# A change to a kernel

A Trainium2 kernel in Tile for eight cores. Each change is traced through the code before it is run; then its result is given, and at the end why.

## The inputs

From the reference program:

~~~python
D_MODEL = 1024
BATCH = 1
SEQ = 256
DEPTH = 2
GRID_W = 64
HEAD_DIM = 64
A_Q_HEADS = 8
A_KV_HEADS = 2
ROPE_THETA = 10000.0
Q_BLOCK = 128
B_HEADS = 4
WIN_R = 8
WIN_C = 16
C_HEADS = 4
CONV_K = 5
GDN_CHUNK = 64
N_EXPERTS = 32
N_GROUPS = 8
TOP_K = 2
D_EXPERT = 512
DN_ALPHA = (2 * DEPTH) ** 0.25
DN_BETA = (8 * DEPTH) ** -0.25
A_Q_W = A_Q_HEADS * HEAD_DIM
A_KV_W = A_KV_HEADS * HEAD_DIM
B_W = B_HEADS * HEAD_DIM
C_W = C_HEADS * HEAD_DIM
IN_SPLITS = (A_Q_W, A_KV_W, A_KV_W,
             B_W, B_W, B_W,
             C_W, C_W, C_W, C_W,
             C_HEADS, C_HEADS, C_HEADS, C_HEADS,
             3 * D_MODEL)
IN_VALUE_BLOCKS = (2, 5, 8)
D_IN = sum(IN_SPLITS)
kernel_name = "hybrid_gqa_natten_gdn_moe_deepnorm"
F32 = jnp.float32
~~~

The reference program's inputs, by name, type and shape, before any split over the cores:

~~~text
x: bfloat16 [1, 256, 1024]
ln0_g: bfloat16 [1024]
ln0_b: bfloat16 [1024]
w_in: bfloat16 [2, 1024, 5648]
q_norm_g: bfloat16 [2, 64]
k_norm_g: bfloat16 [2, 64]
na_rpb: bfloat16 [2, 4, 15, 31]
conv_w: bfloat16 [2, 5, 768]
A_log: bfloat16 [2, 2, 4]
dt_bias: bfloat16 [2, 2, 4]
gdn_norm_g: bfloat16 [2, 64]
w_branch_a: bfloat16 [2, 512, 1024]
w_branch_b: bfloat16 [2, 256, 1024]
w_branch_c: bfloat16 [2, 256, 1024]
w_out: bfloat16 [2, 1024, 1024]
ln1_g: bfloat16 [2, 1024]
ln1_b: bfloat16 [2, 1024]
w_router: bfloat16 [1024, 32]
router_bias: bfloat16 [32]
w1: bfloat16 [2, 32, 1024, 512]
w3: bfloat16 [2, 32, 1024, 512]
w2: bfloat16 [2, 32, 512, 1024]
ln2_g: bfloat16 [2, 1024]
ln2_b: bfloat16 [2, 1024]
~~~

## The kernel

This version passes the check below. Parts that the changes do not touch are left out, as marked.

~~~python
from contextlib import ExitStack
import numpy as np
import concourse.bass as bass
from concourse import mybir
F32 = mybir.dt.float32
F32R = mybir.dt.float32r
BF = mybir.dt.bfloat16
ACT = mybir.ActivationFunctionType
ALU = mybir.AluOpType
AX = mybir.AxisListType
MUL, ADD, SUB, MAX, MIN, EQ, GE, GT = (
    ALU.mult, ALU.add, ALU.subtract, ALU.max, ALU.min, ALU.is_equal, ALU.is_ge, ALU.is_gt,
)
ALPHA = 4.0 ** 0.25
NEG = -1.0e30
CAP = 64
GROUPS = [list(range(8))]
DUMP = None
NOSYNC = mybir.DependencyInfo(mybir.DependencyClass.NoSync, mybir.DependencyReason.DATA)
SYNC = mybir.DependencyInfo(mybir.DependencyClass.Sync, mybir.DependencyReason.DATA)
def input_shard_spec():
    all8 = ("core_a", "core_b", "hbm")
    return {
        "x": (None, all8, None),
        "na_rpb": (None, ("core_a", "core_b"), None, None),
        "A_log": (None, "hbm", ("core_a", "core_b")),
        "dt_bias": (None, "hbm", ("core_a", "core_b")),
        "w1": (None, all8, None, None),
        "w3": (None, all8, None, None),
        "w2": (None, all8, None, None),
    }
def _pack(c):
    offs, cols, o = {}, [], 0
    for k, v in c.items():
        v = np.asarray(v, np.float32)
        offs[k] = (o, v.shape[-1])
        o += v.shape[-1]
        cols.append(v)
    return offs, np.ascontiguousarray(np.concatenate(cols, -1))
def _consts():
# ... lines 41 to 73 left out
    c["rev"] = rev
    return a, b, _pack(c)
def _percore():
    p = np.arange(128)
    blk = (p[:, None] // 64) == (p[None, :] // 64)
    out = []
    for r in range(8):
        d = r % 2
        c = {}
        aft = (p[None, :] > p[:, None]) if d == 0 else (p[None, :] < p[:, None])
        bef = (p[None, :] < p[:, None]) if d == 0 else (p[None, :] > p[:, None])
        eq = np.eye(128, dtype=bool)
        c["ublk"] = blk & (aft | eq)
# ... lines 87 to 93 left out
        for t in range(2):
            for pp in range(128):
                ch = 2 * t + pp // 64
                sm[pp, t, ch if d == 0 else 3 - ch] = 1
        c["smask"] = sm.reshape(128, 8)
        c["nfg"] = np.broadcast_to(np.array([[-1.0, 0.0]] if d == 0 else [[0.0, -1.0]]), (128, 2))
        c["f0"] = np.full((128, 1), 1.0 if d == 0 else 0.0)
        c["f1"] = np.full((128, 1), 0.0 if d == 0 else 1.0)
        lo = p < 64
        hm = (lo == ((r // 2) % 2 == 0))[:, None].astype(np.float32)
# ... lines 104 to 108 left out
    offs = _pack(out[0])[0]
    return offs, np.stack([_pack(c)[1] for c in out])
def kernel(tc, ins, outs):
    nc = tc.nc
    V, S, G, PE = nc.vector, nc.scalar, nc.gpsimd, nc.tensor
    dbg = {}
    with ExitStack() as st:
        cp = st.enter_context(tc.tile_pool(name="cp", bufs=1))
        wp = st.enter_context(tc.tile_pool(name="wp", bufs=1))
        ep = st.enter_context(tc.tile_pool(name="ep", bufs=8))
        wk = st.enter_context(tc.tile_pool(name="wk", bufs=1))
# ... lines 120 to 122 left out
        PB = {"mix": {"g": 3, "a": 2, "b": 1, "m": 2}, "moe": {"w": 4, "o": 2, "m": 2}}
        def PS(tag="m", dt=F32, kind=[None]):
            cnt[0] += 1
            return ppool[0].tile([128, 512 if dt != BF else 1024], dt, tag=tag, bufs=PB[phase[0]][tag], name=f"ps{tag}{cnt[0]}")
        phase = ["mix"]
        def T(shape, tag, dt=F32, pool=None):
            cnt[0] += 1
            return (pool or cur[0]).tile(shape, dt, tag=tag, name=f"{tag}_{cnt[0]}")
        def dump(n, ap):
            if DUMP is not None and (DUMP is True or n in DUMP):
                if ap.dtype == F32R:
                    ap = ap.bitcast(F32)
                d = nc.dram_tensor("dbg_" + n, list(ap.shape), ap.dtype)
                nc.sync.dma_start(out=d[:], in_=ap)
                dbg[n] = "dbg_" + n
        def mm(out, lhsT, rhs, start, stop, **kw):
            return PE.matmul(out, lhsT=lhsT, rhs=rhs, start=start, stop=stop, **kw)
        def f32(ap):
            return ap.bitcast(F32) if ap.dtype == F32R else ap
        gate = [None]
        def ldma(out, in_, eng=None):
            i = (eng or nc.sync).dma_start(out=out, in_=in_)
            if gate[0] is not None:
                tc.add_manual_dep(i.ins, gate[0].ins.name, SYNC, reason="load behind exchange")
            return i
        S.preload_act_table_set("natural_log_exp_and_others")
        pid = nc.sync.partition_id()
        pid_pe = nc.tensor.partition_id()
        pid2 = pid // 2
        pid4 = pid // 4
        podd = (pid + 1) % 2
        w_in = ins["w_in"]
        def load_in(l):
            W = {}
            wi = w_in[l].rearrange("(k p) n -> p k n", p=128)
            wc = T([128, 8, 194], "wc", BF, wp)
# ... lines 159 to 163 left out
            cw = T([5, 192], "cw", BF, wp)
            ldma(cw[:].rearrange("t (j c) -> t j c", j=3), ins["conv_w"][l].rearrange("t (j c) -> t j c", j=3)[:, :, bass.ds(pid2 * 64, 64)])
            sc = T([128, 2], "sc", BF, wp)
            ldma(sc[:, 0:1], ins["A_log"][l, 0, 0:1].partition_broadcast(128), eng)
            ldma(sc[:, 1:2], ins["dt_bias"][l, 0, 0:1].partition_broadcast(128), eng)
            W.update(wc=wc, w16=w16, cw=cw, sc=sc)
            return W
        def load_in2(l, W):
            wi = w_in[l].rearrange("(k p) n -> p k n", p=128)
            wqt = T([128, 8, 6, 64], "wq", BF, wp)
            ldma(wqt[:, :, 0, :], wi[:, :, bass.ds(pid * 64, 64)])
            if l == 0:
                gate[0] = agmark[0]
            for j in range(2):
                ldma(wqt[:, :, 2 * j + 1, :], wi[:, :, bass.ds(pid2 * 64 + (768 + 256 * j), 64)])
            if l == 0:
                gate[0] = None
            ldma(wqt[:, :, 2, :], wi[:, :, bass.ds(pid4 * 64 + 512, 64)])
            ldma(wqt[:, :, 4, :], wi[:, :, bass.ds(pid4 * 64 + 640, 64)])
            ldma(wqt[:, :, 5, :], wi[:, :, bass.ds(pid2 * 64 + 1280, 64)])
            wqf = wqt[:].rearrange("p k s c -> p k (s c)")
            wq, wt = wqf[:, :, 0:256], wqf[:, :, 256:384]
            qgb = T([64, 2], f"qgb{l}", BF, cp)
            eng = G if l == 0 else None
            ldma(qgb[:, 0:1], ins["q_norm_g"][l].rearrange("(p o) -> p o", o=1), eng)
            ldma(qgb[:, 1:2], ins["k_norm_g"][l].rearrange("(p o) -> p o", o=1), eng)
            ggb = T([128, 1], f"ggb{l}", BF, cp)
            for q in range(2):
                ldma(ggb[q * 64:q * 64 + 64, :], ins["gdn_norm_g"][l].rearrange("(p o) -> p o", o=1), eng)
            wg = T([128, 8, 384], "wg", BF, wp)
            for j in range(3):
                ldma(wg[:, :, j * 128:(j + 1) * 128], wi[:, :, bass.ds(pid * 128 + (2576 + 1024 * j), 128)])
# ... lines 196 to 198 left out
        def load_rpb(l, W):
            hk = T([64, 5, 64], "hk", BF, wp)
            rap = ins["na_rpb"][l, 0, bass.ds(podd * 2 + 4, 5), :]
            ldma(hk[:], bass.AP(rap.tensor, rap.offset - 48, [[1, 64], [31, 5], [1, 64]]))
            W["hk"] = hk
        def load_br(l):
            wbr = T([128, 8, 1024], "wbr", BF, wp)
            ldma(wbr[:, 0:4, :], ins["w_branch_a"][l].rearrange("(h p) n -> p h n", p=128))
            ldma(wbr[:, 4:6, :], ins["w_branch_b"][l].rearrange("(h p) n -> p h n", p=128))
            ldma(wbr[:, 6:8, :], ins["w_branch_c"][l].rearrange("(h p) n -> p h n", p=128))
            wo = T([128, 8, 1024], "wo", BF, wp)
            ldma(wo[:], ins["w_out"][l].rearrange("(k p) n -> p k n", p=128))
            return wbr, wo
        def load_ew(l, i):
            e, j = i // 3, i % 3
            if j < 2:
                a = T([128, 8, 512], "ew", BF, ep)
            else:
                a = T([128, 4, 1024], "ew", BF, ep)
            ldma(a[:], ins[("w1", "w3", "w2")[j]][l, e].rearrange("(k p) n -> p k n", p=128))
            return a
        (oa_, ca), (ob_, cb_), (oc_, cc_b) = _consts()
        xs = T([32, 1024], "xs", BF, cp)
        ldma(xs[:], ins["x"][0])
        import ml_dtypes
        ctb = T([128, cc_b.shape[1]], "ctb", BF, cp)
        ldma(ctb[:], nc.inline_tensor(cc_b.astype(ml_dtypes.bfloat16), name="ctb")[:])
        vr = T([16, 128], "vr", BF, cp)
        vr1 = T([64, 128], "vr1", BF, cp)
        ldma(vr[0:8, :], ins["ln0_g"].rearrange("(k p) -> k p", p=128))
        ldma(vr[8:16, :], ins["ln0_b"].rearrange("(k p) -> k p", p=128))
        W0 = {}
        cta = T([128, ca.shape[1]], "cta", F32, cp)
        ldma(cta[:], nc.inline_tensor(ca, name="cta")[:])
        W0.update(load_in(0))
        offp, pc_np = _percore()
        pct = T([128, pc_np.shape[2]], "pct", F32, cp)
        pcd = nc.inline_tensor(pc_np, name="pctab")
        ldma(pct[:], pcd[bass.ds(pid, 1), :, :].rearrange("a p f -> p (a f)"))
        wr = T([128, 8, 32], "wr", BF, cp)
        rb = T([128, 32], "rb", BF, cp)
        ctt = T([128, cb_.shape[1]], "ctt", F32, cp)
        K = {}
        K.update({k: cta[:, o:o + n] for k, (o, n) in oa_.items()})
        K.update({k: ctt[:, o:o + n] for k, (o, n) in ob_.items()})
        K.update({k: pct[:, o:o + n] for k, (o, n) in offp.items()})
        identb = ctb[:, 0:128]
        ustrb = ctb[:, 128:256]
        revb = ctb[0:64, 256:384]
        onesf = T([128, 128], "onesf", F32, cp)
        V.memset(onesf[:], 1.0)
        onesb = T([128, 128], "onesb", BF, cp)
        V.memset(onesb[:], 1.0)
        onesD = T([128, 128], "onesD", F32R, cp)
        V.tensor_scalar(onesD[:], onesf[:], 1.0 / 1024, None, op0=MUL)
        blkr = T([128, 128], "blkr", F32R, cp)
        lnp = {}
        def sigm3(src, dst, shape, tag, sl=slice(0, 128), lns=None, act=False):
            c = T([128] + shape[1:], tag)
            if act:
                S.activation(c[sl], src, ACT.Relu, bias=K["p40"][sl])
                S.activation(c[sl], c[sl], ACT.Exp, scale=-1.0, bias=K["p40"][sl])
            else:
                V.tensor_scalar(c[sl], src, -40.0, None, op0=MAX)
                S.activation(c[sl], c[sl], ACT.Exp, scale=-1.0)
            S.activation(c[sl], c[sl], ACT.Ln, bias=1.0)
            if lns is None:
                return S.activation(dst, c[sl], ACT.Exp, scale=-1.0)
            return S.activation(dst, c[sl], ACT.Exp, scale=-1.0, bias=lns)
        def ln_d(zz, gb, out, tag, eps=None, nwarm=0):
            g, b = gb
            z0 = zz[:]
            zr = T([128, 8, 2, 32], "zzr", F32R, wk)
            ps = PS(tag)
            for hf in range(2):
                ks = slice(4 * hf, 4 * hf + 4)
                S.activation(zr[:, ks, 1, :], zz[:, ks], ACT.Square)
                V.tensor_copy(zr[:, ks, 0, :], zz[:, ks])
                mm(ps[:, 0:256], onesD[:], zr[:, ks].rearrange("p k a t -> p (k a t)"), hf == 0, hf == 1)
            if nwarm:
                pw_ = PS(tag)
                for _ in range(nwarm):
                    mm(pw_[:, 0:512], onesD[:], zr[:].rearrange("p k a t -> p (k a t)"), True, True)
            s = T([128, 4, 32], "lns", F32, wk)
            sh = [128, 8, 32]
            V.tensor_reduce(s[:, 0:2, :], ps[:, 0:256].rearrange("p (k a t) -> p a t k", k=4, a=2), axis=AX.X, op=ADD)
            V.tensor_tensor(s[:, 2, :], s[:, 0, :], s[:, 0, :], op=MUL)
            V.tensor_tensor(s[:, 1, :], s[:, 1, :], s[:, 2, :], op=SUB)
            S.activation(s[:, 3, :], s[:, 1, :], ACT.Ln, bias=K["e5"] if eps is None else eps)
            S.activation(s[:, 3, :], s[:, 3, :], ACT.Exp, scale=-0.5)
            V.tensor_tensor(out, z0, s[:, 0:1, :].to_broadcast(sh), op=SUB)
            V.tensor_tensor(out, out, g.unsqueeze(2).to_broadcast(sh), op=MUL)
            V.tensor_tensor(out, out, s[:, 3:4, :].to_broadcast(sh), op=MUL)
            V.tensor_tensor(out, out, b.unsqueeze(2).to_broadcast(sh), op=ADD)
        def split(src, hs, eng=None):
            (V.tensor_copy if eng is None else eng)(hs[:, :, 0:32], src)
            V.tensor_tensor(hs[:, :, 32:64], src, hs[:, :, 0:32], op=SUB)
        def exchange(pairs, src=None, **kw):
            if src is not None:
                pairs = [(pairs, src)]
            dsts = [d for d, _ in pairs]
            with tc.collective(replica_groups=GROUPS, shared_outs=dsts, sems=1) as cc:
                (recv,) = cc.sems
                inc = 0
                for d, s in pairs:
                    inc += cc.remote_dma_broadcast_einops(d, s, remote_sem=recv, **kw)
                cc.wait_inc(recv, inc, acquire=dsts)
        def open_ag():
            hag = T([128, 2, 8, 256], "hag", BF, wk)
            ces = ExitStack()
            cc = ces.enter_context(tc.collective(replica_groups=GROUPS, shared_outs=[hag[:]], sems=2))
            return hag, cc, ces
        def warm(src, n, tag="m"):
            ps = PS(tag)
            for _ in range(n):
                mm(ps[0:64, 0:src.shape[1]], src[:, 0:64], src, True, True)
        def prep(l, W):
            tmp = T([128, 8, 2, 8], "w16t", F32, wp)
            V.tensor_tensor(tmp[:], W["w16"][:].rearrange("p k (a b) -> p k a b", a=2),
                            K["sel8"].unsqueeze(1).unsqueeze(1).to_broadcast([128, 8, 2, 8]), op=MUL)
            t2 = T([128, 8, 2], "w16u", F32, wp)
            V.tensor_reduce(t2[:], tmp[:], axis=AX.X, op=ADD)
            V.tensor_copy(W["wc"][:, :, 192:194], t2[:])
            cw = W["cw"]
# ... lines 323 to 332 left out
            W["nA"] = T([128, 1], "nA", F32, wp)
            S.activation(W["nA"][:], W["sc"][:, 0:1], ACT.Exp)
            V.tensor_scalar(W["nA"][:], W["nA"][:], -1.0, None, op0=MUL)
            W["dtb"] = T([128, 1], "dtb", F32, wp)
# ... lines 337 to 340 left out
        def prep2(l, W):
# ... lines 342 to 355 left out
            mm(ps[:, 0:320], revb, W["hk"][:].rearrange("p a b -> p (a b)"), True, True)
            bias = T([128, 4, 64], "bias", F32, wp)
            psv = ps[:, 0:320].rearrange("p (a b) -> p a b", a=5)
            for q2 in range(2):
                sl = slice(q2 * 64, q2 * 64 + 64)
                V.tensor_tensor(bias[sl], psv[sl, 1 - q2:5 - q2, :],
                                K["wmask"][sl, :].unsqueeze(1).to_broadcast([64, 4, 64]), op=ADD)
            W["bias"] = bias
        def attend(scores, nt, va, tg, pt, rq=None):
            m = T([128, 2], "atm" + tg)
            V.tensor_reduce(m[:, 0:nt], scores, axis=AX.X, op=MAX, negate=True)
            P = T([128, nt, 256], "y2" + tg, F32R)
            sm = T([128, 2], "ats" + tg)
            if rq is not None:
                V.tensor_tensor(m[:], m[:], rq[:], op=MUL)
            for t in range(nt):
                S.activation(P[:, t, :], scores[:, t, :], ACT.Exp, bias=m[:, t:t + 1], accum_out=sm[:, t:t + 1],
                             scale=1.0 if rq is None else rq[:, t:t + 1])
            V.reciprocal(sm[:, 0:nt], sm[:, 0:nt])
            dg = T([128, nt, 128], "atd" + tg, F32R)
# ... lines 376 to 382 left out
            PT = T([128, nt * 256], "sA" + tg, F32R)
            S.copy(PT[:, 0:2 * n], ps[:, 0:2 * n])
            py = PS(pt)
            for kt in range(2):
                last = mm(py[:, 0:n], va[:, kt, :], PT[:, kt * n:(kt + 1) * n], kt == 0, kt == 1)
            return py, last
        H = slice(64, 128)
        L = slice(0, 64)
# ... lines 391 to 393 left out
        for l in range(2):
            scope = ExitStack()
            phase[0] = "mix"
            cur[0] = scope.enter_context(tc.tile_pool(name=f"mix{l}", bufs=1, reuse_waits="tile"))
            ppool[0] = scope.enter_context(tc.tile_pool(name=f"pmix{l}", bufs=1, space=bass.MemoryType.PSUM, reuse_waits="tile"))
            W = Wn
            if l == 0:
                AG = open_ag()
# ... lines 402 to 411 left out
                dump("h0", hT[:])
            hs = T([128, 8, 64], "hs", BF, wk)
            hag, cc, ces = AG
            s1, s2 = cc.sems
            V.tensor_copy(hs[:, :, 0:32], hT[:])
            n1 = cc.remote_dma_broadcast_einops(hag[:, 0], hs[:, :, 0:32], remote_sem=s1, repeat="R p f t -> S p f (R t)")
            lo_ = V.tensor_tensor(hs[:, :, 32:64], hT[:], hs[:, :, 0:32], op=SUB)
            if l == 0:
                agmark = [lo_]
                load_in2(0, W0)
                load_rpb(0, W0)
                ldma(ctt[:], nc.inline_tensor(cb_, name="ctt")[:])
                def load_small():
                    for i, n in enumerate(("ln1_g", "ln1_b", "ln2_g", "ln2_b")):
                        ldma(vr1[16 * i:16 + 16 * i, :], ins[n].rearrange("l (k p) -> (l k) p", p=128))
                    ldma(wr[:], ins["w_router"].rearrange("(k p) n -> p k n", p=128))
                    ldma(rb[:], ins["router_bias"][:].partition_broadcast(128))
                load_small()
            n2 = cc.remote_dma_broadcast_einops(hag[:, 1], hs[:, :, 32:64], remote_sem=s2, repeat="R p f t -> S p f (R t)")
            cc.wait_inc(s1, n1, acquire=[hag[:, 0]])
            cc.wait_inc(s2, n2, acquire=[hag[:, 1]])
            ces.close()
            warm(hs[:].rearrange("p a b -> p (a b)"), 8)
            if l == 0:
                V.tensor_copy(blkr[:], K["blk"])
                for i in range(2):
                    G.tensor_copy(ub2[:, i, :], K["ublk"])
                G.tensor_copy(blkb[:], K["blk"])
                G.tensor_copy(smb[:], K["smask"])
                prep(0, W)
            def zproj():
                pz = PS("m")
                for j in range(2):
                    for k in range(8):
                        mm(pz[:, j * 64:(j + 1) * 64], W["wz"][:, k, j * 128:(j + 1) * 128], hs[:, k, :], k == 0, k == 7)
                zv = T([128, 2, 32], "zv")
                V.tensor_reduce(zv[:], pz[:, 0:128].rearrange("p (h a t) -> p h t a", h=2, a=2), axis=AX.X, op=ADD)
                zs = T([128, 2, 32], "zs")
                sigm3(zv[:], zs[:], [128, 2, 32], "zc")
                V.tensor_tensor(zs[:], zs[:], zv[:], op=MUL)
                return zs
            if l:
                zs = zproj()
            def proj(out, w, c0, c1, after=None, nh=2):
                i = 0
                for hl in range(nh):
                    for k in range(8):
                        ins_ = mm(out, w[:, k, c0:c1], hag[:, hl, k, :], i == 0, i == 8 * nh - 1)
                        if after is not None and i == 0:
                            tc.add_manual_dep(ins_.ins, after.ins.name, NOSYNC, reason="fill the exchange")
                        i += 1
                return ins_
            pcv = PS("g")
            mark = proj(pcv[0:66, 0:256], W["wc"], 128, 194)
            pcq = PS("g")
            proj(pcq[:, 0:256], W["wc"], 0, 128)
            gate[0] = mark
            wbr, wo = load_br(l)
            EX = [load_ew(l, i) for i in range(4)]
            gate[0] = None
            xq = T([128, 2, 260], "xq", BF)
            xv = T([64, 260], "xv")
# ... lines 474 to 476 left out
            G.memset(xv[:, 258:260], 0.0)
            with tc.high_priority():
                xg = T([128, 256], "xg")
                V.tensor_copy(xg[64:66, :], pcv[64:66, 0:256])
                S.copy(xv[:, 2:258], pcv[0:64, 0:256])
                pX = PS("a")
                for t in range(2):
                    mm(pX[:, 2 * t:2 * t + 2], xg[64:66, t * 128:(t + 1) * 128], K["ident"][64:66, 64:66], True, True)
                X2 = T([128, 2, 2], "X2")
                V.tensor_copy(X2[:], pX[:, 0:4].rearrange("p (t a) -> p t a", t=2))
                S.copy(xq[:, 0, 2:258], pcq[:, 0:256])
                V.tensor_tensor(xq[:, 1, 2:258], pcq[:, 0:256], xq[:, 0, 2:258], op=SUB)
            Yr = T([128, 8, 64], "Yr")
            YrC = T([128, 8, 32], "YrC")
            gr = T([128, 768], "wc", F32, wp)
            ces = ExitStack()
            cc = ces.enter_context(tc.collective(replica_groups=GROUPS, shared_outs=[Yr[:], YrC[:], gr[:]], sems=4))
            pqk = PS("m")
            for half in range(2):
                proj(pqk[:, half * 256:(half + 1) * 256], W["wq"], half * 128, (half + 1) * 128)
            Xa = T([128, 512], "Xa", F32)
            xac = S.copy(Xa[:], pqk[:])
            va = T([128, 2, 2, 128], "va", F32R)
            for tt in range(2):
                ps = PS("m")
                i = 0
                for hl in range(2):
                    for k in range(8):
                        mm(ps[:, 0:128], hag[:, hl, k, tt * 128:(tt + 1) * 128], W["wt"][:, k, :], i == 0, i == 15)
                        i += 1
                S.copy(va[:, :, tt, :].rearrange("p a (d c) -> p a d c", d=2),
                       ps[:, 0:128].rearrange("p (a c) -> p a c", a=2).unsqueeze(2).to_broadcast([128, 2, 2, 64]))
            hp = ExitStack()
            hp.enter_context(tc.high_priority())
            pyq = PS("g")
            for j in range(10):
# ... lines 513 to 576 left out
            D = T([128, 2, 3, 128], "D")
# ... lines 578 to 583 left out
            tc.add_manual_dep(xac.ins, dex.ins.name, NOSYNC, reason="keep the copy off the gate path")
# ... lines 585 to 602 left out
            NM = T([128, 2, 2, 128], "NM2", F32)
# ... lines 604 to 617 left out
            QKm = T([128, 2, 128], "QKm", F32)
            def late():
                for t in range(2):
                    qs, ks = pt_[:, t * 128:t * 128 + 64], pt_[:, t * 128 + 64:t * 128 + 128]
                    S.activation(qn[:, t, 0:64], qs, ACT.Copy, scale=-1.0)
                    V.tensor_tensor(kp[:, t], ks.unsqueeze(1).to_broadcast([128, 3, 64]),
                                    ek4[:, t, 0:3].unsqueeze(2).to_broadcast([128, 3, 64]), op=MUL)
                V.tensor_tensor(QKm[:], pqk2[:, 0:256].rearrange("p (t c) -> p t c", t=2), D[:, :, 1, :], op=MUL)
            rf = f32(r[:])
            for lev in range(6):
                NMp = NM
                if lev < 5:
# ... lines 630 to 635 left out
                    NM = T([128, 2, 2, 128], f"NM{(lev + 1) % 2}", F32R)
# ... lines 637 to 648 left out
            def bterm(s_):
                for t in range(2):
                    mm(pS[0:64, s_ * 64:(s_ + 1) * 64], f32(kp[:, t, s_, :]), f32(r[:, t, 64:128]), s_ == 0 and t == 0, False, skip_group_check=True)
# ... lines 652 to 658 left out
            AT = T([64, 2, 64], "AT")
# ... lines 660 to 662 left out
            for s_ in (1, 2):
                psl = pS[0:64, s_ * 64:(s_ + 1) * 64]
                mm(psl, AT[:, s_ - 1, :], St[:, s_ - 1, 0, :], False, True, skip_group_check=True)
                if s_ == 1:
                    V.tensor_copy(St[:, 1, 0, :], psl)
# ... lines 668 to 672 left out
            for t in range(2):
                cs = slice(t * 128, (t + 1) * 128)
                mm(po[:, cs], r[:, t, :], QKm[:, t, :], t == 0, False, skip_group_check=True)
                mm(po[:, cs], qn[:, t, :], dE[:, t, :], False, False, skip_group_check=True)
            QE = T([64, 256], "QE")
            S.copy(QE[:], po[0:64, 0:256])
            n_ = 0
            for c, s_, j in ((1, 0, 1), (2, 0, 2), (2, 1, 1), (1, 1, 2), (0, 2, 2), (3, 2, 1)):
                n_ += 1
                mm(po[H, c * 64:(c + 1) * 64], St[:, s_, j, :], QE[:, c * 64:(c + 1) * 64], False, n_ == 6, skip_group_check=True)
            YC = T([128, 8, 32], "Y")
            poc = po[H, 0:256].rearrange("p (s t) -> p s t", s=8)
            S.activation(YC[L], poc, ACT.Copy, scale=K["mC"][L, :])
            V.tensor_scalar(YC[H], poc, K["mC"][H, :], None, op0=MUL)
            hp.close()
            if l == 0:
                prep2(0, W)
            dump(f"Xa{l}", Xa[:])
            YAB = T([128, 8, 64], "YAB")
# ... lines 692 to 698 left out
            V.scalar_tensor_tensor(sB[:, 0:256], pS2[:, 0:256], 0.125,
                                   W["bias"][:].rearrange("p a b -> p (a b)"), op0=MUL, op1=ADD)
            py, _ = attend(sB[:, 0:256].unsqueeze(1), 1, va[:, 1], "b", "b")
            for i in range(2):
                V.tensor_scalar(YAB[:, 4 * i:4 * i + 4, 32:64], py[:, 0:128].rearrange("p (s t) -> p s t", s=4), K[f"mB{i}"], None, op0=MUL)
            sA = T([64, 512], "sA", F32R)
            S.activation(sA[:], f32(Xa[0:64, :]), ACT.Square)
            pn = PS("a")
            mm(pn[:, 0:256], blkr[0:64, :], sA[:, 256:512], True, True)
            for t in range(2):
                mm(pn[:, 256 + 2 * t:258 + 2 * t], sA[:, t * 128:(t + 1) * 128], blkr[0:64, 0:2], True, True)
            sI = T([64, 256], "sgc2")
            S.activation(sI[:], pn[0:64, 0:256], ACT.Ln, bias=K["e6"][0:64, :], scale=1.0 / 64)
            S.activation(sI[:], sI[:], ACT.Exp, scale=-0.5)
            rq = T([128, 2], "rq")
            S.activation(rq[:], pn[:, 256:260].rearrange("p (a b) -> p a b", b=2)[:, :, 0], ACT.Ln, bias=K["e6"], scale=1.0 / 64)
            S.activation(rq[:], rq[:], ACT.Exp, scale=-0.5)
            y0 = [T([64, 256], "sqq"), T([64, 256], "yc")]
            y1 = T([64, 512], "y1")
# ... lines 718 to 723 left out
            for i in (1, 0):
                ysl = slice(i * 256, (i + 1) * 256)
                V.tensor_tensor(y0[1][:] if i else y1[:, ysl], y0[i][:], y2[:, i, :], op=ADD)
                if i:
                    V.tensor_tensor(y1[:, ysl], y0[1][:], sI[:], op=MUL)
# ... lines 729 to 733 left out
            V.tensor_scalar(YAB[:, :, 0:32], py[:, 0:256].rearrange("p (s t) -> p s t", s=8), K["mA"], None, op0=MUL)
            dump(f"YAB{l}", YAB[:])
            dump(f"YC{l}", YC[:])
            if l == 0:
                ps = PS("m", BF)
                PE.transpose(ps[:, 0:64], vr1[:, :], identb[0:64, 0:64])
                vt1 = T([128, 64], "vt1", F32, cp)
                V.tensor_copy(vt1[:], ps[:, 0:64])
                for i in range(2):
                    lnp[f"1{i}"] = (vt1[:, 8 * i:8 * i + 8], vt1[:, 16 + 8 * i:24 + 8 * i])
                    lnp[f"2{i}"] = (vt1[:, 32 + 8 * i:40 + 8 * i], vt1[:, 48 + 8 * i:56 + 8 * i])
                zs = zproj()
            V.tensor_scalar(zs[:], zs[:], W["gg"][:], None, op0=MUL)
            gt = T([128, 8, 64], "gt")
            gt2 = T([128, 8, 32], "xg")
            def gates(b, after=None):
                pg = PS("m")
                proj(pg[:, 0:256], W["wg"], b * 128, (b + 1) * 128, after, 2 - l)
                return sigm3(pg[:, 0:256].rearrange("p (s t) -> p s t", s=8), gt[:, :, b * 32:(b + 1) * 32] if b < 2 else gt2[:], [128, 8, 32], "gc", lns=K["lna"], act=True)
            s1, s2, s3, s4 = cc.sems
            a2a = "R p S f -> S p R f"
            grA = gr[:, 0:512].rearrange("p (r f) -> p r f", r=8)
            grB = gr[:, 512:768].rearrange("p (r f) -> p r f", r=8)
            n1 = cc.remote_dma_broadcast_einops(Yr[:], YAB[:], remote_sem=s1, rearrange=a2a)
            n2 = cc.remote_dma_broadcast_einops(YrC[:], YC[:], remote_sem=s2, rearrange=a2a)
            gates(0)
            gates(1)
            n3 = cc.remote_dma_broadcast_einops(grA, gt[:], remote_sem=s3, rearrange=a2a)
            gate[0] = gates(2)
            n4 = cc.remote_dma_broadcast_einops(grB, gt2[:], remote_sem=s4, rearrange=a2a)
            cc.wait_inc(s1, n1, acquire=[Yr[:]])
            cc.wait_inc(s2, n2, acquire=[YrC[:]])
            cc.wait_inc(s3, n3, acquire=[grA])
            cc.wait_inc(s4, n4, acquire=[grB])
            ces.close()
            ys = T([128, 8, 64], "qkn", BF)
            ya = T([128, 6, 32], "xq")
            Yp = Yr[:].rearrange("p (j q) f -> p j q f", q=2)
            V.tensor_tensor(ya[:, 0:4], Yp[:, :, 0, 0:32], Yp[:, :, 1, 0:32], op=ADD)
            V.tensor_reduce(ya[:, 4:6], Yr[:, :, 32:64].rearrange("p (j q) t -> p j t q", q=4), axis=AX.X, op=ADD)
            split(ya[:], ys[:, 0:6])
            EX += [load_ew(l, i) for i in range(4, 8)]
            gate[0] = None
            pbr = [PS("a"), PS("a")]
            def branches(hf):
                p_ = pbr[hf]
                for b, (lo, hi) in enumerate(((0, 4), (4, 6))):
                    for dt in range(4):
                        d_ = (hf * 4 + dt) * 128
                        for s_ in range(lo, hi):
                            for hl in range(2):
                                mm(p_[:, b * 128 + dt * 32:b * 128 + (dt + 1) * 32], wbr[:, s_, d_:d_ + 128], ys[:, s_, hl * 32:hl * 32 + 32],
                                        s_ == lo and hl == 0, s_ == hi - 1 and hl == 1)
            branches(0)
            with tc.high_priority():
                oc = T([128, 2, 32], "oc")
                V.tensor_reduce(oc[:], YrC[:].rearrange("p (j q) t -> p j t q", q=4), axis=AX.X, op=ADD)
                o2 = T([128, 2, 32], "o2", F32R)
                V.tensor_tensor(o2[:], oc[:], oc[:], op=MUL)
                pn = PS("g")
                mm(pn[:, 0:64], blkr[:], o2[:].rearrange("p a b -> p (a b)"), True, True)
                o3 = T([128, 2, 32], "o3")
                S.activation(o3[:], pn[:, 0:64].rearrange("p (a b) -> p a b", a=2), ACT.Ln, bias=K["e6"], scale=1.0 / 64)
                S.activation(o3[:], o3[:], ACT.Exp, scale=-0.5)
                ocz = T([128, 2, 32], "ocz")
                V.tensor_tensor(ocz[:], oc[:], zs[:], op=MUL)
                V.tensor_tensor(ocz[:], ocz[:], o3[:], op=MUL)
                split(ocz[:], ys[:, 6:8])
                dump(f"ys{l}", ys[:])
                pbc = [PS("g"), PS("g")]
                def branch_c(hf):
                    for dt in range(4):
                        for s_ in (6, 7):
                            d_ = (hf * 4 + dt) * 128
                            mm(pbc[hf][:, dt * 64:(dt + 1) * 64], wbr[:, s_, d_:d_ + 128], ys[:, s_, :], s_ == 6, s_ == 7)
                branch_c(0)
            branches(1)
            branch_c(1)
            ms = []
            for hf in range(2):
                ks = slice(hf * 4, hf * 4 + 4)
                ab = T([128, 2, 4, 32], ("sg1", "yq")[hf])
                bc = T([128, 4, 32], ("xv", "sg2")[hf])
                m_ = T([128, 4, 64], f"sgc{hf + 1}", BF)
                with tc.high_priority():
                    V.tensor_tensor(ab[:], pbr[hf][:, 0:256].rearrange("p (b k t) -> p b k t", b=2, k=4),
                                    grA[:, ks, :].rearrange("p k (b t) -> p b k t", b=2), op=MUL)
                    V.tensor_tensor(ab[:, 0], ab[:, 0], ab[:, 1], op=ADD)
                    V.tensor_reduce(bc[:], pbc[hf][:, 0:256].rearrange("p (k a t) -> p k t a", k=4, a=2), axis=AX.X, op=ADD)
                    V.tensor_tensor(bc[:], bc[:], grB[:, ks, :], op=MUL)
                    V.tensor_tensor(bc[:], bc[:], ab[:, 0], op=ADD)
                    split(bc[:], m_, S.copy)
                ms.append(m_)
            pw = [PS("g"), PS("m")]
            for hf in range(2):
                for dt in range(4):
                    mm(pw[hf][:, dt * 64:(dt + 1) * 64], identb, hs[:, hf * 4 + dt, :], dt == 0, False, skip_group_check=True)
            for kh in range(2):
                for dt in range(8):
                    for k in range(4):
                        mm(pw[dt // 4][:, (dt % 4) * 64:(dt % 4 + 1) * 64], wo[:, kh * 4 + k, dt * 128:(dt + 1) * 128], ms[kh][:, k, :],
                           False, kh == 1 and k == 3 and dt % 4 == 3, skip_group_check=True)
            zz = T([128, 8, 32], "zz", F32, wk)
            for hf in range(2):
                V.tensor_reduce(zz[:, hf * 4:hf * 4 + 4], pw[hf][:, 0:256].rearrange("p (k a t) -> p k t a", k=4, a=2), axis=AX.X, op=ADD)
            h1 = T([128, 8, 32], "h1", F32, wk)
            ln_d(zz, lnp[f"1{l}"], h1[:], "g", K["e5h"])
            dump(f"h1{l}", h1[:])
            scope.close()
            phase[0] = "moe"
            cur[0] = scope.enter_context(tc.tile_pool(name=f"moe{l}", bufs=1, reuse_waits="tile"))
            ppool[0] = scope.enter_context(tc.tile_pool(name=f"pmoe{l}", bufs=1, space=bass.MemoryType.PSUM, reuse_waits="tile"))
            h1a = T([128, 2, 2048], "h1a", BF)
            cA = T([128, 2, 36], "cA")
            ces = ExitStack()
            cc = ces.enter_context(tc.collective(replica_groups=GROUPS, shared_outs=[h1a[:], cA[:]], sems=3))
            h1s = T([128, 8, 64], "h1s", BF)
            split(h1[:], h1s)
            pl = PS()
            i = 0
# ... lines 854 to 859 left out
            V.tensor_scalar(c_[:], pl[0:32, 0:32], -40.0, None, op0=MAX)
            S.activation(c_[:], c_[:], ACT.Exp, scale=-1.0)
            S.activation(c_[:], c_[:], ACT.Ln, bias=1.0)
            S.activation(sg[:], c_[:], ACT.Exp, scale=-1.0)
            se = T([32, 8, 4], "se")
            V.tensor_tensor(se[:].rearrange("p a b -> p (a b)"), sg[:], rb[0:32, :], op=ADD)
# ... lines 866 to 875 left out
            gm = T([32, 2], "gm")
            V.tensor_reduce(gm[:, 0:1], tp[:, 3], axis=AX.X, op=MAX)
            V.tensor_scalar(tp[:, 4], tp[:, 3], gm[:, 0:1], None, op0=EQ)
            cb = T([32, 8, 4], "cb")
            V.tensor_tensor(cb[:], se[:], tp[:, 2].unsqueeze(2).to_broadcast([32, 8, 4]), op=GE)
            V.tensor_tensor(cb[:], cb[:], tp[:, 4].unsqueeze(2).to_broadcast([32, 8, 4]), op=MUL)
            V.tensor_tensor(cb[:].rearrange("p a b -> p (a b)"), cb[:].rearrange("p a b -> p (a b)"), sg[:], op=MUL)
            V.tensor_reduce(gm[:, 1:2], cb[:].rearrange("p a b -> p (a b)"), axis=AX.X, op=ADD)
            V.reciprocal(gm[:, 1:2], gm[:, 1:2])
            payc = T([32, 36], "payc")
# ... lines 886 to 888 left out
            NH = 2 if l == 0 else 1
            pay = T([32, NH * 1024], "pay", BF)
            for hl in range(NH):
                pt = PS("m", BF)
                for k in range(8):
                    PE.transpose(pt[0:32, k * 128:(k + 1) * 128], h1s[:, k, hl * 32:(hl + 1) * 32], identb)
                for hf in range(2):
                    c0, c1 = hf * 512, hf * 512 + 512
                    (S.copy if hl else V.tensor_copy)(pay[:, hl * 1024 + c0:hl * 1024 + c1], pt[0:32, c0:c1])
            s1, s2, s3 = cc.sems
            kw = dict(repeat="R (q j) f -> S (j R) q f", sizes={"q": 2})
            n1 = cc.remote_dma_broadcast_einops(h1a[:, :, 0:1024], pay[:, 0:1024], remote_sem=s1, **kw)
            n2 = cc.remote_dma_broadcast_einops(cA[:], payc[:], remote_sem=s2, **kw)
            if NH == 2:
                n3 = cc.remote_dma_broadcast_einops(h1a[:, :, 1024:2048], pay[:, 1024:2048], remote_sem=s3, **kw)
            cc.wait_inc(s2, n2, acquire=[cA[:]])
            cc.wait_inc(s1, n1, acquire=[h1a[:, :, 0:1024]])
            if NH == 2:
                cc.wait_inc(s3, n3, acquire=[h1a[:, :, 1024:2048]])
            ces.close()
            warm(h1s[:].rearrange("p a b -> p (a b)"), 8, "o")
            gmA = cA[:, :, 32:36].bitcast(BF)
# ... lines 911 to 927 left out
            YD = F32 if l == 0 else BF
# ... lines 929 to 932 left out
            HR = 64 * NH
            cm = T([128, 2, 4], "cm")
            def chunk(c, first):
# ... lines 936 to 958 left out
                def up_mm(e):
                    pa_, pb_ = PS("w"), PS("w")
                    for w_, p_ in ((EX[3 * e], pa_), (EX[3 * e + 1], pb_)):
                        for f in range(4):
                            for k in range(8):
                                for hl in range(NH):
                                    mm(p_[:, f * 64:(f + 1) * 64], w_[:, k, f * 128:(f + 1) * 128], xsel[:, k, hl, :],
                                       k == 0 and hl == 0, k == 7 and hl == NH - 1)
                    return pa_, pb_
# ... lines 968 to 984 left out
                def down(e):
                    for n in range(2):
                        for f in range(4):
                            mm(po2[n][0:HR, :], hds[e][:, f].rearrange("p a b -> p (a b)"), EX[3 * e + 2][:, f, n * 512:(n + 1) * 512],
                               e == 0 and f == 0, e == 3 and f == 3)
# ... lines 990 to 1005 left out
                PT = T([128, 8, 2, 16], "PT2", BF)
# ... lines 1007 to 1050 left out
            for i in range(2):
                cc.wait_inc(s12[i], ns[i], acquire=[yr[:, i]])
            ces.close()
            if l == 0:
                AG = open_ag()
# ... lines 1056 to 1080 left out
        n1 = cc.remote_dma_broadcast_einops(oa[:], ob[:], remote_sem=cc.sems[0], repeat="R p f -> S p R f")
        cc.wait_inc(cc.sems[0], n1, acquire=[oa[:]])
        ces.close()
        nc.sync.dma_start(out=outs[0][0].rearrange("(r p) f -> p r f", p=32), in_=oa[:])
# ... lines 1085 to 1088 left out
~~~

## The check

Each version is built for the chip and then run in the instruction-level simulator with its race detector on. The run must end, and the outputs must be finite and agree with the reference within bounds. A version can fail by a data race, a semaphore race, a deadlock, NaN or inf, wrong values, a read of memory that it has not written, or a refusal by the build. The simulator fills memory that was never written with NaN and refuses most reads of bytes that still belong to an earlier tile. Tile gives a tile its slot at its first write; tiles of one tag take their slots in the order in which the code first writes them, while other ready work may be reordered; a deadlock over slots is found when the kernel is built.

## Change 1, to the kernel above

~~~diff
--- before.py
+++ after.py
@@ -140,6 +140,9 @@
         def f32(ap):
             return ap.bitcast(F32) if ap.dtype == F32R else ap
         gate = [None]
+        g2a = [None]
+        def order(late, early):
+            tc.add_manual_dep(late.ins, early.ins.name, NOSYNC, reason="order on one engine")
         def ldma(out, in_, eng=None):
             i = (eng or nc.sync).dma_start(out=out, in_=in_)
             if gate[0] is not None:
@@ -176,8 +179,6 @@
                 gate[0] = agmark[0]
             for j in range(2):
                 ldma(wqt[:, :, 2 * j + 1, :], wi[:, :, bass.ds(pid2 * 64 + (768 + 256 * j), 64)])
-            if l == 0:
-                gate[0] = None
             ldma(wqt[:, :, 2, :], wi[:, :, bass.ds(pid4 * 64 + 512, 64)])
             ldma(wqt[:, :, 4, :], wi[:, :, bass.ds(pid4 * 64 + 640, 64)])
             ldma(wqt[:, :, 5, :], wi[:, :, bass.ds(pid2 * 64 + 1280, 64)])
@@ -256,7 +257,7 @@
         def sigm3(src, dst, shape, tag, sl=slice(0, 128), lns=None, act=False):
             c = T([128] + shape[1:], tag)
             if act:
-                S.activation(c[sl], src, ACT.Relu, bias=K["p40"][sl])
+                g2a[0] = S.activation(c[sl], src, ACT.Relu, bias=K["p40"][sl])
                 S.activation(c[sl], c[sl], ACT.Exp, scale=-1.0, bias=K["p40"][sl])
             else:
                 V.tensor_scalar(c[sl], src, -40.0, None, op0=MAX)
@@ -292,7 +293,7 @@
             V.tensor_tensor(out, out, b.unsqueeze(2).to_broadcast(sh), op=ADD)
         def split(src, hs, eng=None):
             (V.tensor_copy if eng is None else eng)(hs[:, :, 0:32], src)
-            V.tensor_tensor(hs[:, :, 32:64], src, hs[:, :, 0:32], op=SUB)
+            return V.tensor_tensor(hs[:, :, 32:64], src, hs[:, :, 0:32], op=SUB)
         def exchange(pairs, src=None, **kw):
             if src is not None:
                 pairs = [(pairs, src)]
@@ -427,6 +428,7 @@
                     ldma(wr[:], ins["w_router"].rearrange("(k p) n -> p k n", p=128))
                     ldma(rb[:], ins["router_bias"][:].partition_broadcast(128))
                 load_small()
+            gate[0] = None
             n2 = cc.remote_dma_broadcast_einops(hag[:, 1], hs[:, :, 32:64], remote_sem=s2, repeat="R p f t -> S p f (R t)")
             cc.wait_inc(s1, n1, acquire=[hag[:, 0]])
             cc.wait_inc(s2, n2, acquire=[hag[:, 1]])
@@ -794,7 +796,8 @@
                 mm(pn[:, 0:64], blkr[:], o2[:].rearrange("p a b -> p (a b)"), True, True)
                 o3 = T([128, 2, 32], "o3")
                 S.activation(o3[:], pn[:, 0:64].rearrange("p (a b) -> p a b", a=2), ACT.Ln, bias=K["e6"], scale=1.0 / 64)
-                S.activation(o3[:], o3[:], ACT.Exp, scale=-0.5)
+                o3e = S.activation(o3[:], o3[:], ACT.Exp, scale=-0.5)
+                order(g2a[0], o3e)
                 ocz = T([128, 2, 32], "ocz")
                 V.tensor_tensor(ocz[:], oc[:], zs[:], op=MUL)
                 V.tensor_tensor(ocz[:], ocz[:], o3[:], op=MUL)
@@ -816,13 +819,15 @@
                 bc = T([128, 4, 32], ("xv", "sg2")[hf])
                 m_ = T([128, 4, 64], f"sgc{hf + 1}", BF)
                 with tc.high_priority():
-                    V.tensor_tensor(ab[:], pbr[hf][:, 0:256].rearrange("p (b k t) -> p b k t", b=2, k=4),
+                    abm = V.tensor_tensor(ab[:], pbr[hf][:, 0:256].rearrange("p (b k t) -> p b k t", b=2, k=4),
                                     grA[:, ks, :].rearrange("p k (b t) -> p b k t", b=2), op=MUL)
                     V.tensor_tensor(ab[:, 0], ab[:, 0], ab[:, 1], op=ADD)
                     V.tensor_reduce(bc[:], pbc[hf][:, 0:256].rearrange("p (k a t) -> p k t a", k=4, a=2), axis=AX.X, op=ADD)
                     V.tensor_tensor(bc[:], bc[:], grB[:, ks, :], op=MUL)
                     V.tensor_tensor(bc[:], bc[:], ab[:, 0], op=ADD)
-                    split(bc[:], m_, S.copy)
+                    if hf:
+                        order(abm, spl)
+                    spl = split(bc[:], m_, S.copy)
                 ms.append(m_)
             pw = [PS("g"), PS("m")]
             for hf in range(2):
~~~

### Trace

1. The diff, hunk by hunk.
   - Hunk 1 adds the holder `g2a` and `order(late, early)`, a `NOSYNC` edge that places `late` after `early`.
   - Hunk 2 removes the early `gate[0] = None` in `load_in2` for layer 0. The later loads there (`wqt` slots 2, 4, 5, `qgb`, `ggb`, `wg` among them) stay gated.
   - Hunk 3 stores the Relu of `sigm3(act=True)` in `g2a[0]`.
   - Hunk 4 makes `split` return its subtract.
   - Hunk 5 clears the gate after `load_small()`, for both layers.
   - Hunk 6 names the last Exp on `o3` and calls `order(g2a[0], o3e)`.
   - Hunk 7 names the `ab` multiply and the split's subtract, and for `hf == 1` calls `order(abm, spl)`.
   - No tile, tag, bank, semaphore, shape or index changes.

2. Gate lifetime, layer 0. `agmark = [lo_]` is set before `load_in2(0, W0)`, and `gate[0] = agmark[0]` follows the first `wq` load. From there every `ldma` gets a `SYNC` edge on `lo_`, among them the `wq` slots, `qgb`, `ggb`, `wg`, `hk`, `ctt`, `vr1`, `wr`, `rb`. `gate[0] = None` then runs before `n2`. Each edge adds a wait to a load and removes none, so the load's readers still wait for the load itself.

3. Can `lo_` depend on one of the newly gated loads? `lo_` reads `hT` and `hs[:, :, 0:32]`. `hT` is written in lines left out (402 to 411), which are traced before these loads. A read traced ahead of the load that fills its tile would have been a read of unwritten memory in the version that passes, `ctt` included. So `lo_` has no path from them. The edge runs from earlier `lo_` to later loads, and there is no cycle.

4. Queue blocking. `qgb` and `ggb` are issued with `eng = G` in layer 0, so the GpSimd queue may now stand at a wait for `lo_`. `lo_` is VectorE work from `hT`, whose producers are traced earlier. It needs no peer data from this gather: `n1` sends the high half and the waits `s1`, `s2` come later. If `n1` or `n2` shares that queue, each core still reaches `lo_` locally and then sends, so no core holds another for ever. The SP queue similarly stands only until `lo_`.

5. Gate lifetime, layer 1. `gate[0] = None` is outside the `if l == 0:` block. In layer 1 the next printed loads are `load_br` and `load_ew` after `gate[0] = mark`, which overwrites the gate anyway. No printed load lies between. Clearing it could drop only a performance edge, since the loads carry their own data and slot dependencies under Tile.

6. Which instruction is in `g2a[0]` at `order(g2a[0], o3e)`? The calls with `act=True` are in `gates`: `gates(0)`, `gates(1)`, `gates(2)` overwrite it in turn. `zproj` uses the default `act=False`. Nothing printed between `gates(2)` and the order call uses `sigm3`. So it is the Relu of `gates(2)`, in both layers, and is never `None`.

7. This edge points from an instruction traced earlier to one traced later. Is that form meaningful? `tc.add_manual_dep(xac.ins, dex.ins.name, NOSYNC, ...)` has the same form: `xac` copies `Xa` before `D` exists and `dex` is named later. Edges are recorded and drawn in the pass pipeline at compile time. Both ends here are ScalarE activations, whose queue the Trainium skill describes as strict FIFO, so a `NOSYNC` edge is enough for start order. No data passes through the edge, so completion order is not needed.

8. Does the edge close a cycle? The new order is `o3e` -> Relu of `gates(2)` -> Exp, Ln, Exp into `gt2` -> `n4` -> wait on `s4`. The producers of `o3e` backwards are: Ln on `pn`; the matmul of `blkr` and `o2`; `o2` from `oc`; `oc` from `YrC`; `YrC` from `cc.wait_inc(s2, n2, acquire=[YrC[:]])`. `n2` sends `YC`, written before any gate. `grB` is not in that chain; its first reader is `V.tensor_tensor(bc[:], bc[:], grB[:, ks, :], op=MUL)`, later. So no data path leads from `gt2` back to `o3e`.

9. Across cores: `s2` collects the `n2` sends of all eight cores, and no `n2` depends on `gates(2)`. Every core therefore reaches `o3e`, then the third gate, then its `n4`, and `s4` fills on all. The values `n1` to `n4` are unchanged and each has its own semaphore, so no count can be met by another send.

10. Is the wait on `s2` forced behind `n4` because `n4` is written first? `n4` is traced before all four waits. The waits name separate regions (`Yr`, `YrC`, `grA`, `grB`) and separate semaphores, and only `grB` is what `n4` fills. The printed lines give no dependency of the `YrC` acquire on `n4`, and other ready work may be reordered past an unready send. `ces.close()` comes before the read of `YrC`; nothing printed makes it a barrier over all four. This stays the place where an unseen rule of the collective would matter.

11. Slots. The third gate's `c` (tag `gc`, one slot) follows that of `gates(1)`, freed by its final Exp into `gt`. `gt2` (tag `xg`) follows the earlier tiles of tag `xg`, among them the one read long before by `pX` matmuls. `pg` takes one of two `m` banks and holds it until the delayed Relu. Between there and `o3e` the new tiles are `qkn`, `xq`, four `ew`, `oc`, `o2`, `o3`, two `a` banks and one `g` bank, none under `m`, `gc` or `xg`. The next `m` bank is `pw[1]`, written after `ms`, well past `o3e`. So holding `pg` longer starves nothing that `o3e` needs.

12. The PE queue. `pn` may stand after `branches(0)`, which reads `ys` from `Yr` (wait `s1`) and `wbr`, gated by `mark`. Neither needs gate 2. The `load_ew(l, i)` for 4 to 7 are gated by the Exp that `gates(2)` returns, so they start later; their readers are the expert matmuls, after `h1`. There is no way back to `o3e`.

13. `order(abm, spl)`. Trip `hf = 0`: `if hf` is false, and `spl` gets the subtract of split 0. Trip `hf = 1`: `abm` is this trip's multiply and `spl` is still trip 0's, because the assignment follows the call. Both are on VectorE. Trip 0's subtract needs `bc` (tag `xv`), `grB`, `pbc[0]`, and `S.copy` into `m_`. None reads `ab` of trip 1 (tag `yq`), `sg2` or `pbr[1]`. The edge follows trace order, so no cycle.

14. Operands and values. No instruction gained or lost an operand, so access rules and PSUM flags stand as they were. `split` gains a return value and no other caller uses it. The tracked dependencies of `gt2`, `grB`, `ab`, `ms` remain, so the same values flow.

15. Weighing. The riskiest change is the backward edge from the third gate's Relu to `o3e`, which could only fail as a deadlock. It closes at `cc.wait_inc(s2, n2, acquire=[YrC[:]])`, fed by `YC` and not by `gt2`. The longer gate is acyclic because `lo_` precedes its loads. The forecast is a pass, with the remaining doubt on a deadlock inside the collective's handling of sends and waits.

Verdict before the run: it passes the check (chance of passing: 83 in 100).

### Result

The version deadlocked.

~~~text
concourse.bass_interp.DeadlockException: Deadlock detected!
Core 0, ins I-819, InstActivation from kernel.py::260 deadlocked waiting for instruction I-900, InstActivation from kernel.py::799 to start in instruction I-819
Core 0, ins I-820, InstActivation from kernel.py::261 deadlocked waiting for instruction I-819, InstActivation from kernel.py::260 to complete in instruction I-820
Core 0, ins I-821, InstActivation from kernel.py::265 deadlocked waiting for instruction I-820, InstActivation from kernel.py::261 to complete in instruction I-821
Core 0, ins I-822, InstActivation from kernel.py::268 deadlocked waiting for instruction I-821, InstActivation from kernel.py::265 to complete in instruction I-822
Core 0, ins I-823, InstRemoteDMABroadcastHostgenTriggerAnt from kernel.py::765 deadlocked waiting for instruction I-822, InstActivation from kernel.py::268 to complete in instruction I-823
Core 0, ins I-824, InstRemoteWaitInc from kernel.py::766 deadlocked waiting for instruction I-823, InstRemoteDMABroadcastHostgenTriggerAnt from kernel.py::765 to start in instruction I-824
Core 0, ins I-825, InstRemoteWaitInc from kernel.py::767 deadlocked waiting for instruction I-824, InstRemoteWaitInc from kernel.py::766 to start in instruction I-825
Core 0, ins I-826, InstRemoteWaitInc from kernel.py::768 deadlocked waiting for instruction I-825, InstRemoteWaitInc from kernel.py::767 to start in instruction I-826
Core 0, ins I-827, InstRemoteWaitInc from kernel.py::769 deadlocked waiting for instruction I-823, InstRemoteDMABroadcastHostgenTriggerAnt from kernel.py::765 to complete in instruction I-827
Core 0, ins I-827, InstRemoteWaitInc from /
~~~

## Why change 1 failed

Another version passed the same check. Against the failing version (the hunks that bear on the fault; one other is left out):

~~~diff
--- before.py
+++ after.py
@@ -254,10 +253,12 @@
         V.tensor_scalar(onesD[:], onesf[:], 1.0 / 1024, None, op0=MUL)
         blkr = T([128, 128], "blkr", F32R, cp)
         lnp = {}
-        def sigm3(src, dst, shape, tag, sl=slice(0, 128), lns=None, act=False):
+        def sigm3(src, dst, shape, tag, sl=slice(0, 128), lns=None, act=False, after=None):
             c = T([128] + shape[1:], tag)
             if act:
-                g2a[0] = S.activation(c[sl], src, ACT.Relu, bias=K["p40"][sl])
+                a_ = S.activation(c[sl], src, ACT.Relu, bias=K["p40"][sl])
+                if after is not None:
+                    order(a_, after)
                 S.activation(c[sl], c[sl], ACT.Exp, scale=-1.0, bias=K["p40"][sl])
             else:
                 V.tensor_scalar(c[sl], src, -40.0, None, op0=MAX)
@@ -748,10 +749,10 @@
             V.tensor_scalar(zs[:], zs[:], W["gg"][:], None, op0=MUL)
             gt = T([128, 8, 64], "gt")
             gt2 = T([128, 8, 32], "xg")
-            def gates(b, after=None):
+            def gates(b, after=None, act_after=None):
                 pg = PS("m")
                 proj(pg[:, 0:256], W["wg"], b * 128, (b + 1) * 128, after, 2 - l)
-                return sigm3(pg[:, 0:256].rearrange("p (s t) -> p s t", s=8), gt[:, :, b * 32:(b + 1) * 32] if b < 2 else gt2[:], [128, 8, 32], "gc", lns=K["lna"], act=True)
+                return sigm3(pg[:, 0:256].rearrange("p (s t) -> p s t", s=8), gt[:, :, b * 32:(b + 1) * 32] if b < 2 else gt2[:], [128, 8, 32], "gc", lns=K["lna"], act=True, after=act_after)
             s1, s2, s3, s4 = cc.sems
             a2a = "R p S f -> S p R f"
             grA = gr[:, 0:512].rearrange("p (r f) -> p r f", r=8)
@@ -761,19 +762,31 @@
             gates(0)
             gates(1)
             n3 = cc.remote_dma_broadcast_einops(grA, gt[:], remote_sem=s3, rearrange=a2a)
-            gate[0] = gates(2)
-            n4 = cc.remote_dma_broadcast_einops(grB, gt2[:], remote_sem=s4, rearrange=a2a)
             cc.wait_inc(s1, n1, acquire=[Yr[:]])
             cc.wait_inc(s2, n2, acquire=[YrC[:]])
-            cc.wait_inc(s3, n3, acquire=[grA])
-            cc.wait_inc(s4, n4, acquire=[grB])
-            ces.close()
             ys = T([128, 8, 64], "qkn", BF)
             ya = T([128, 6, 32], "xq")
             Yp = Yr[:].rearrange("p (j q) f -> p j q f", q=2)
             V.tensor_tensor(ya[:, 0:4], Yp[:, :, 0, 0:32], Yp[:, :, 1, 0:32], op=ADD)
             V.tensor_reduce(ya[:, 4:6], Yr[:, :, 32:64].rearrange("p (j q) t -> p j t q", q=4), axis=AX.X, op=ADD)
             split(ya[:], ys[:, 0:6])
+            with tc.high_priority():
+                oc = T([128, 2, 32], "oc")
+                V.tensor_reduce(oc[:], YrC[:].rearrange("p (j q) t -> p j t q", q=4), axis=AX.X, op=ADD)
+                o2 = T([128, 2, 32], "o2", F32R)
+                V.tensor_tensor(o2[:], oc[:], oc[:], op=MUL)
+                pn = PS("g")
+                mm(pn[:, 0:64], blkr[:], o2[:].rearrange("p a b -> p (a b)"), True, True)
+                o3 = T([128, 2, 32], "o3")
+                S.activation(o3[:], pn[:, 0:64].rearrange("p (a b) -> p a b", a=2), ACT.Ln, bias=K["e6"], scale=1.0 / 64)
+                o3e = S.activation(o3[:], o3[:], ACT.Exp, scale=-0.5)
+                ocz = T([128, 2, 32], "ocz")
+                V.tensor_tensor(ocz[:], oc[:], zs[:], op=MUL)
+            gate[0] = gates(2, act_after=o3e)
+            n4 = cc.remote_dma_broadcast_einops(grB, gt2[:], remote_sem=s4, rearrange=a2a)
+            cc.wait_inc(s3, n3, acquire=[grA])
+            cc.wait_inc(s4, n4, acquire=[grB])
+            ces.close()
             EX += [load_ew(l, i) for i in range(4, 8)]
             gate[0] = None
             pbr = [PS("a"), PS("a")]
@@ -788,18 +801,6 @@
                                         s_ == lo and hl == 0, s_ == hi - 1 and hl == 1)
             branches(0)
             with tc.high_priority():
-                oc = T([128, 2, 32], "oc")
-                V.tensor_reduce(oc[:], YrC[:].rearrange("p (j q) t -> p j t q", q=4), axis=AX.X, op=ADD)
-                o2 = T([128, 2, 32], "o2", F32R)
-                V.tensor_tensor(o2[:], oc[:], oc[:], op=MUL)
-                pn = PS("g")
-                mm(pn[:, 0:64], blkr[:], o2[:].rearrange("p a b -> p (a b)"), True, True)
-                o3 = T([128, 2, 32], "o3")
-                S.activation(o3[:], pn[:, 0:64].rearrange("p (a b) -> p a b", a=2), ACT.Ln, bias=K["e6"], scale=1.0 / 64)
-                o3e = S.activation(o3[:], o3[:], ACT.Exp, scale=-0.5)
-                order(g2a[0], o3e)
-                ocz = T([128, 2, 32], "ocz")
-                V.tensor_tensor(ocz[:], oc[:], zs[:], op=MUL)
                 V.tensor_tensor(ocz[:], ocz[:], o3[:], op=MUL)
                 split(ocz[:], ys[:, 6:8])
                 dump(f"ys{l}", ys[:])
~~~

The fault is a cycle through the send `n4`. `order(g2a[0], o3e)` makes the Relu of `gates(2)` wait for the Exp on `o3`: I-819 waits for I-900 to start. I-820, I-821 and I-822 are the rest of that gate, and they fill `gt2`. The send of `gt2`, I-823, waits for I-822.

I-824 is `cc.wait_inc(s1, ...)`, and it waits for I-823 to start. I-825, the wait on `s2`, waits for I-824 to start. Yet `o3e` needs `pn`, `o2`, `oc` and so `YrC`, which `cc.wait_inc(s2, n2, acquire=[YrC[:]])` acquires. I-900 therefore needs I-825, which needs I-823, which needs I-900. The message is cut before it prints the link from I-900 to I-825, so that link is read from the code.

The deciding rule comes from the message: one collective's wait declarations are placed behind the send written before them. Here a `wait_inc` by itself holds no engine at run time, and later accesses to the buffers in its `acquire=` wait for its count, but its place in the build's order still counts.

In the repair, the waits on `s1` and `s2` and the whole chain to `o3e` are written before `gates(2, act_after=o3e)` and `n4`; only the waits on `s3` and `s4` follow. The edge stays and now points backwards in the text; the cycle is gone because the wait that `o3e` needs no longer stands behind `n4`.

Before change 1 the same send and waits stood in this order, but no edge tied `gates(2)` to `o3e`.

On a chip. The build stops while the instructions are being ordered, so no program exists and nothing reaches a chip.

The trace in hindsight. Step 10 asked the right question and closed it wrongly. It held that "The printed lines give no dependency of the `YrC` acquire on `n4`" and let other ready work pass an unready send. Separate regions and semaphores were taken as proof of free order, with nothing checked about the declarations of one collective among themselves. The text shows `n4 = cc.remote_dma_broadcast_einops(grB, gt2[:], ...)` directly above the four `cc.wait_inc` lines, while the new edge makes `n4` need the result of the second. That text order was the warning; the rule that turns it into a dependency is confirmed only by I-824 and I-825 in the message.

Step 8 followed the `s2` wait back only to `n2` and `YC`, and ignored that the wait itself is placed behind `n4`. Step 9's "Every core therefore reaches `o3e`" fails with it. Step 12 is wrong too: `branches(0)` reads `Yr` through the `s1` wait, and I-824 stands behind the third gate's send. Step 15 ranked the right edge first but called it closed.

To carry over. When a manual edge makes a send's source wait for a result that comes out of another wait of the same collective, check that this wait is written before the send; the message shows the waits kept behind a send that precedes them in the text.
